# A change to a kernel

A Trainium2 kernel in raw Bass. Each change is traced through the code before it is run; then its result is given, and at the end why.

## The inputs

From the reference program:

~~~python
D_MODEL = 1024
BATCH = 1
SEQ = 1024
DEPTH = 1
CHUNK = 64
HEAD_DIM = 64
D_MIX = D_MODEL
DA = 3 * D_MIX // 8
DC = D_MIX // 4
DB = D_MIX - DA - DC
HA = DA // HEAD_DIM
HB = DB // HEAD_DIM
CONV_K = 4
LORA_W = 64
LORA_A = 64
LORA_G = 128
LORA_V = 32
RWKV_SIZES = (DB, DB, DB, LORA_W, LORA_A, LORA_G)
RWKV_COLS = sum(RWKV_SIZES)
S5_GC = 16
S5_G = DC // S5_GC
S5_P = 64
IN_SIZES = (DA, DA, DA, HA, HA, RWKV_COLS, DC)
IN_COLS = sum(IN_SIZES)
N_GROUPS = 4
EXPERTS_PER_GROUP = 8
N_EXPERTS = N_GROUPS * EXPERTS_PER_GROUP
TOP_K = 2
D_EXPERT = D_MODEL // 2
ROW_BLOCK = 128
NORM_EPS = 1e-6
HEAD_NORM_EPS = 1e-5
RWKV_GN_EPS = 64e-5
L2_EPS = 1e-12
IN_SPLITS = [int(s) for s in np.cumsum(IN_SIZES)[:-1]]
RWKV_SPLITS = [int(s) for s in np.cumsum(RWKV_SIZES)[:-1]]
kernel_name = 'hybrid_mlstm_rwkv7_s5_hmoe_adaln'
~~~

The reference program's inputs, by name, type and shape:

~~~text
x: float32 [1, 1024, 1024]
c: float32 [1, 1024]
ada_w: float32 [1, 1024, 6144]
ada_b: float32 [1, 6144]
norm_mix: float32 [1, 1024]
norm_ffn: float32 [1, 1024]
norm_final: float32 [1024]
w_in: float32 [1, 1024, 2828]
w_out: float32 [1, 1024, 1024]
mlstm_conv_w: float32 [1, 4, 384]
mlstm_conv_b: float32 [1, 384]
mlstm_w_q: float32 [1, 6, 64, 64]
mlstm_w_k: float32 [1, 6, 64, 64]
mlstm_b_i: float32 [1, 6]
mlstm_b_f: float32 [1, 6]
mlstm_norm_w: float32 [1, 384]
rwkv_mu: float32 [1, 1408]
rwkv_w0: float32 [1, 384]
rwkv_w_up: float32 [1, 64, 384]
rwkv_a0: float32 [1, 384]
rwkv_a_up: float32 [1, 64, 384]
rwkv_g_up: float32 [1, 128, 384]
rwkv_k_k: float32 [1, 384]
rwkv_k_a: float32 [1, 384]
rwkv_r_k: float32 [1, 6, 64]
rwkv_ln_w: float32 [1, 384]
rwkv_ln_b: float32 [1, 384]
rwkv_v0: float32 [0, 384]
rwkv_v_dn: float32 [0, 384, 32]
rwkv_v_up: float32 [0, 32, 384]
s5_a_re: float32 [1, 16, 64]
s5_a_im: float32 [1, 16, 64]
s5_log_dt: float32 [1, 16]
s5_b_re: float32 [1, 16, 64, 16]
s5_b_im: float32 [1, 16, 64, 16]
s5_c_re: float32 [1, 16, 16, 64]
s5_c_im: float32 [1, 16, 16, 64]
s5_d: float32 [1, 256]
s5_glu_w: float32 [1, 256, 256]
s5_glu_b: float32 [1, 256]
moe_w_rg: float32 [1, 1024, 4]
moe_b_rg: float32 [1, 4]
moe_w_re: float32 [1, 1024, 32]
moe_b_re: float32 [1, 32]
moe_w1: float32 [1, 32, 1024, 512]
moe_w3: float32 [1, 32, 1024, 512]
moe_w2: float32 [1, 32, 512, 1024]
~~~

## The kernel

This version passes the check below. Parts that the changes do not touch are left out, as marked.

~~~python
from contextlib import ExitStack, contextmanager
import numpy as np
import concourse.bass as bass
from concourse import mybir
F32 = mybir.dt.float32
I32 = mybir.dt.int32
ALU = mybir.AluOpType
ACT = mybir.ActivationFunctionType
AX = mybir.AxisListType
P = 128
D = 1024
S = 1024
KT = D // P
NT = S // P
HD = 64
DA, DB, DC = 384, 384, 256
HA, HB = DA // HD, DB // HD
QA = DA // P
# ... lines 19 to 23 left out
QS = G5 // 2
J5, M5 = 8, S // 8
NG, EPG, NE = 4, 8, 32
# ... lines 27 to 55 left out
class Chain:
    def __init__(self, eng, sem):
        self.eng, self.sem, self.n = eng, sem, 0
    def add(self, ins):
        ins.then_inc(self.sem, 1)
        self.n += 1
    def sync(self):
        if self.n:
            self.eng.wait_ge(self.sem, self.n)
    def link(self, ins):
        self.add(ins)
        self.sync()
# ... lines 68 to 70 left out
    def sem(name):
        taken.append(nc.alloc_semaphore(name))
        return taken[-1]
# ... lines 74 to 88 left out
    ps, hT = t["ps"], t["hT"]
    with ExitStack() as ctx:
        sb = lambda n, s, d=F32: ctx.enter_context(nc.sbuf_tensor(n, s, d))
        sem = ctx.enter_context(phase_semaphores(nc))
# ... lines 93 to 96 left out
        mod = sb("n1_mod", [P, 2, KT])
        ss = sb("n1_ss", [P, NT])
        rstd = sb("n1_rstd", [P, NT])
        const_in, x_in = sem("n1_const_in"), [sem(f"n1_x_in{i}") for i in range(4)]
        w_in = [sem(f"n1_ada_in{n}") for n in range(4)]
        cond_tanh, cond_ready, padded = sem("n1_cond_tanh"), sem("n1_cond_ready"), sem("n1_padded")
        sums_ready, var_ready, root_ready = sem("n1_sums"), sem("n1_var"), sem("n1_root")
        h_ready, tr_done, tr_taken = sem("n1_h_ready"), sem("n1_tr_done"), sem("n1_tr_taken")
        row_done, row_taken = sem("n1_row_done"), sem("n1_row_taken")
# ... lines 106 to 211 left out
    ps = t["ps"]
    with ExitStack() as ctx:
        sb = lambda n, s, d=F32: ctx.enter_context(nc.sbuf_tensor(n, s, d))
        sem = ctx.enter_context(phase_semaphores(nc))
# ... lines 216 to 229 left out
        turn = sb("pa_turn", [P, 2, QS, M5])
        tmp = sb("pa_tmp", [P, 2, QS * (J5 + 1) * GC])
# ... lines 232 to 238 left out
        small_in, pads = sem("pa_small_in"), sem("pa_pads")
# ... lines 240 to 246 left out
        yt_done, yt_taken, dve_c = sem("pa_yt_done"), sem("pa_yt_taken"), sem("pa_dve")
# ... lines 248 to 470 left out
                mm, tr, ident = nc.tensor.matmul, nc.tensor.transpose, t["ident"][:, :]
# ... lines 472 to 557 left out
def phase_b(nc, t, io):
    ps = t["ps"]
    pB, at, bt, bonus, ec = t["pB"], t["a_til"], t["b_hat"], t["bonus"], t["chunk_decay"]
    with ExitStack() as ctx:
        sb = lambda n, s, d=F32: ctx.enter_context(nc.sbuf_tensor(n, s, d, side="right"))
        sem = ctx.enter_context(phase_semaphores(nc))
# ... lines 564 to 569 left out
        small_in = sem("pb_small_in")
# ... lines 571 to 575 left out
        kk_ready, sq_ready, ss_done, ss_taken, root = (sem("pb_kk"), sem("pb_sq"), sem("pb_ss_done"),
                                                       sem("pb_ss_taken"), sem("pb_root"))
        rk_ready, bon_done, bon_taken, q_free = sem("pb_rk"), sem("pb_bon_done"), sem("pb_bon_taken"), sem("pb_q_free")
        dve_c = sem("pb_dve")
        H = VO // 2
# ... lines 581 to 757 left out
def phase_c(nc, t, io):
    ps = t["ps"]
    pB, at, bt = t["pB"], t["a_til"], t["b_hat"]
    with ExitStack() as ctx:
        sb = lambda n, s, d=F32: ctx.enter_context(nc.sbuf_tensor(n, s, d, side="right"))
        sem = ctx.enter_context(phase_semaphores(nc))
# ... lines 764 to 786 left out
        small_in, zeroed = sem("pc_small_in"), sem("pc_zeroed")
# ... lines 788 to 798 left out
        var_ready, root = sem("pc_var"), sem("pc_root")
# ... lines 800 to 802 left out
        dve_c, pool_c = sem("pc_dve"), sem("pc_pool")
# ... lines 804 to 819 left out
        with nc.Block() as block:
# ... lines 821 to 835 left out
            def _(pool):
# ... lines 837 to 839 left out
                qk = t["qk"]
# ... lines 841 to 850 left out
            def _(act):
# ... lines 852 to 866 left out
                def take_pow(i, s, h):
# ... lines 868 to 871 left out
                    src = pow_bank(h)[:, 0:(384 if two else 192)].rearrange("p (b h n) -> p b h n", h=3, n=HD)
# ... lines 873 to 929 left out
            def _(dve):
# ... lines 931 to 938 left out
                def moments(i):
                    yi, ov, vv, bc = out_views(i)
# ... lines 941 to 948 left out
                def out_scaled(i):
                    yi, ov, vv, bc = out_views(i)
# ... lines 951 to 974 left out
                def add(i, s, h):
                    hs = slice(3 * h, 3 * h + 3)
                    if s == 1:
                        dve.wait_ge(x_init, i + 1)
                    else:
                        dve.wait_ge(added[h], NAD * i + AD[s])
                    dve.wait_ge(st_done[h], NST * i + s + 1)
                    V.tensor_tensor(X[:, i % 2, hs, :], X[:, i % 2, hs, :], heads3(sum_bank(h)), ALU.add
                                    ).then_inc(added[h], 1)
# ... lines 984 to 1016 left out
                    ch.add(V.tensor_copy(id2[chunk_rows[c], :], t["ident"][chunk_rows[c], chunk_rows[c]]))
# ... lines 1018 to 1066 left out
            def _(pe):
                mm, tr = nc.tensor.matmul, nc.tensor.transpose
                def turn(i):
                    n = slice(i * P, (i + 1) * P)
                    n1 = slice(1 + i * P, 1 + (i + 1) * P)
                    if i:
                        pe.wait_ge(added[0], NAD * i)
                        pe.wait_ge(added[1], NAD * i)
                        pe.wait_ge(copied[0], NCP * i)
                    for b in range(3):
                        for q in range(QB):
                            src = (bt[:, q, n], pB[:, 3 + q, n1], pB[:, 6 + q, n1])[b]
                            last = tr(ps[b][:, q * P:(q + 1) * P], src, t["ident"][:, :])
                        last.then_inc(tr_done, 1)
# ... lines 1081 to 1207 left out
                pe.wait_ge(small_in, 48)
# ... lines 1209 to 1263 left out
def phase_d(nc, t, io):
    ps = t["ps"]
    pB, vo, qk = t["pB"], t["vo"], t["qk"]
    qT, tanhs = t["a_til"], t["b_hat"]
    WV = HD + 2
    G = NT * HA
    cst, wqk, nw = t["pd_cst"], t["pd_wqk"], t["pd_nw"]
    small_in = t["pd_small_in"]
    with ExitStack() as ctx:
        sb = lambda n, s, d=F32: ctx.enter_context(nc.sbuf_tensor(n, s, d, side="right"))
        sem = ctx.enter_context(phase_semaphores(nc))
        B = sb("pd_B", [P, QA, P])
        vaug = sb("pd_vaug", [P, NT, HA, WV])
        A4 = sb("pd_A4", [G, 4, P])
# ... lines 1278 to 1291 stand in the diff
        gt_done, f_ready, f_exp, f_ln = sem("pd_gt_done"), sem("pd_f_ready"), sem("pd_f_exp"), sem("pd_f_ln")
        ends_ready, ends_done, mp_ready, mp_done = sem("pd_ends_ready"), sem("pd_ends_done"), sem("pd_mp_ready"), sem("pd_mp_done")
        m_ready, m_out, mb_in = sem("pd_m_ready"), sem("pd_m_out"), [sem(f"pd_mb_in{i}") for i in range(NT)]
# ... lines 1295 to 1298 left out
        masked, e_ready, sc_done, p_ready = sem("pd_masked"), sem("pd_e_ready"), sem("pd_sc_done"), sem("pd_p_ready")
        kt_done, kw_ready = sem("pd_kt_done"), sem("pd_kw_ready")
        it_done, ia_done, h_taken = sem("pd_it_done"), sem("pd_ia_done"), sem("pd_h_taken")
        c_done, c_ready = sem("pd_c_done"), sem("pd_c_ready")
        y_ready, yt_done, yt_taken = sem("pd_y_ready"), sem("pd_yt_done"), sem("pd_yt_taken")
        var_ready, root, y_late = sem("pd_var"), sem("pd_root"), sem("pd_y_late")
        o_ready, mean_ready, dev_ready, sq_ready, factor_ready = (sem("pd_o"), sem("pd_mean"), sem("pd_dev"), sem("pd_sq"),
                                                                  sem("pd_factor"))
        dve_c, pool_c = sem("pd_dve"), sem("pd_pool")
# ... lines 1308 to 1311 left out
        causal = cst[:, c0 + QA * P:c0 + (QA + 1) * P]
        ORDER = [0, 2, 4, 1, 3, 5]
        cx = pB[:, 3:6, 1:]
# ... lines 1315 to 1335 stand in the diff
                Q = nc.gpsimd
# ... lines 1337 to 1350 stand in the diff
                    ch.link(Q.tensor_tensor(num, num, bu(mom[:, 3, i, :]), ALU.mult))
                    pool.wait_ge(o_ready, 1)
                    Q.tensor_tensor(out_gate(i), out_gate(i), num, ALU.mult).then_inc(y_ready, 1)
# ... lines 1354 to 1357 left out
                for i in range(NT):
                    Q.tensor_copy(vaug[:, i, :, 0:HD], vo[:, i, 0:DA].rearrange("p (h n) -> p h n", h=HA)).then_inc(prep, 1)
# ... lines 1360 to 1373 left out
            def _(act):
                A = nc.scalar.activation
                def weights(i):
                    for n, h in enumerate(ORDER):
# ... lines 1378 to 1395 stand in the diff
                A(tanhs[:, 0, :], qk[:, 0, CONV_K - 1:], ACT.Tanh, scale=0.5).then_inc(cv_tanh, 1)
                act.wait_ge(b_done, 1)
                A(B[:, :, :].rearrange("p q n -> p (q n)"), ps[6][:, 0:DA], ACT.Copy, scale=0.5 * 0.0625).then_inc(b_taken, 1)
                act.wait_ge(f_ready, 1)
                A(fz[:, :], fz[:, :], ACT.Exp, scale=-1.0).then_inc(f_exp, 1)
                for q in range(1, QA):
                    A(tanhs[:, q, :], qk[:, q, CONV_K - 1:], ACT.Tanh, scale=0.5).then_inc(cv_tanh, 1)
                act.wait_ge(f_exp, 1)
                A(fz[:, :], fz[:, :], ACT.Ln, bias=1.0).then_inc(f_ln, 1)
# ... lines 1405 to 1407 left out
                A(A4[:, 1:4, :], A4[:, 1:4, :], ACT.Exp).then_inc(exps, 1)
                for g in range(4, 6):
                    take_q(g)
                act.wait_ge(gc_done, 1)
# ... lines 1412 to 1432 stand in the diff
                ch = Chain(dve, dve_c)
                V = nc.vector
                h6 = lambda a: a.rearrange("p (h n) -> p h n", h=HA)
                bcast = lambda a, n: a.unsqueeze(2).broadcast_to([P, HA, n])
# ... lines 1437 to 1444 left out
                def keys(i):
# ... lines 1446 to 1448 left out
                    V.tensor_tensor(h6(kw[:, i % 2, :]), h6(ps[7][:, 0:DA]), bcast(gcol[:, 3, i, :], HD), ALU.mult
                                    ).then_inc(kw_ready, 1)
                def scores(i):
                    for b in range(2):
                        dve.wait_ge(sc_done, 2 * i + b + 1)
                        dve.wait_ge(e_ready, 6 * i + 3 * b + 3)
                        if i:
                            dve.wait_ge(ia_done, i)
                        V.tensor_tensor(Pm[:, 3 * b:3 * b + 3, :], ps[2 + b][:, 0:DA].rearrange("p (h n) -> p h n", h=3),
                                        E[:, 3 * b:3 * b + 3, :], ALU.mult).then_inc(p_ready, 1)
                def state(i):
# ... lines 1460 to 1462 left out
                    ch.link(V.tensor_tensor(C[:, :, :], C[:, :, :], dec[:, :, i:i + 1].broadcast_to([P, QA, WV]), ALU.mult))
                    dve.wait_ge(c_done, i + 1)
                    V.tensor_tensor(C[:, :, :], C[:, :, :], ps[6][:, 0:QA * WV].rearrange("p (q n) -> p q n", q=QA), ALU.add
                                    ).then_inc(c_ready, 1)
# ... lines 1467 to 1476 stand in the diff
                    dve.wait_ge(h_taken, i + 1)
                    V.tensor_scalar(m[:, 1, :], h[:, :, HD + 1], 1.0 / HD, None, ALU.mult).then_inc(mean_ready, 1)
# ... lines 1479 to 1485 left out
                def spread(i):
                    m = mom[:, :, i, :]
                    dve.wait_ge(sq_ready, i + 1)
                    ch.link(V.tensor_reduce(m[:, 2, :], scr[:, i % 2, :, :], AX.X, ALU.add))
                    ch.add(V.scalar_tensor_tensor(m[:, 2, :], m[:, 2, :], 4.0 / HD, m[:, 4, :], ALU.mult, ALU.mult))
                def variance(g):
                    m = mom[:, 2, tiles(g), :]
                    ch.sync()
                    V.tensor_scalar(m, m, 4.0 * HEAD_EPS, None, ALU.add).then_inc(var_ready, 1)
                def factor(g):
                    n = tiles(g)
                    dve.wait_ge(root, g + 1)
# ... lines 1498 to 1504 stand in the diff
                    ch.link(V.tensor_tensor(num, num, bu(mom[:, 3, i, :]), ALU.mult))
                    dve.wait_ge(o_ready, 1)
                    V.tensor_tensor(out_gate(i), out_gate(i), num, ALU.mult).then_inc(y_late, 1)
                dve.wait_ge(small_in, 48)
# ... lines 1509 to 1512 left out
                V.scalar_tensor_tensor(fz[:, :], bc_[:, :], -1.0, bc_[:, :], ALU.mult, ALU.max).then_inc(f_ready, 1)
# ... lines 1514 to 1569 left out
            def _(pe):
                mm, tr = nc.tensor.matmul, nc.tensor.transpose
                ident = t["ident"]
                def keys(i):
                    if i:
                        pe.wait_ge(kw_ready, i)
# ... lines 1576 to 1578 left out
                def scores(i):
                    n = slice(i * P, (i + 1) * P)
                    for b in range(2):
                        if i:
                            pe.wait_ge(p_ready, 2 * (i - 1) + b + 1)
# ... lines 1584 to 1597 left out
                def state(i):
                    pe.wait_ge(kw_ready, i + 1)
# ... lines 1600 to 1605 left out
                def intra(i):
                    if i:
                        pe.wait_ge(h_taken, i)
                    for s, h in enumerate(ORDER):
                        pe.wait_ge(p_ready, 2 * i + s // 3 + 1)
                        last = mm(ps[4][:, h * WV:(h + 1) * WV], Pm[:, s, :], vaug[:, i, h, :], start=True, stop=True)
                    last.then_inc(ia_done, 1)
                def turn(i):
                    if i < POOL_Y:
# ... lines 1615 to 1626 stand in the diff
                pe.wait_ge(small_in, 48)
                for q in range(QA):
                    last = mm(ps[6][:, q * P:(q + 1) * P], wqk[:, 0, q, :], wqk[:, 1, q, :], start=True, stop=True)
# ... lines 1630 to 1639 left out
                mm(ps[1][0:HA, 0:2 * NT], by_head, ends[:, :, :].rearrange("p a i -> p (a i)"), start=True, stop=True
                   ).then_inc(ends_done, 1)
# ... lines 1642 to 1647 stand in the diff
                for k in range(4):
                    last = tr(ps[6][:, k * G:(k + 1) * G], A4[:, k, :], ident[0:G, 0:G])
# ... lines 1650 to 1657 left out
                for i in range(NT):
                    inter(i)
# ... lines 1660 to 1674 stand in the diff
def w2_slot(t, u):
    return t["wout"][:, :, :].rearrange("p (s k) n -> p s (k n)", s=2)[:, u, :]
def load_w13(eng, io, t, u, expert, c):
    n = slice(c * (W13 // CHUNKS), (c + 1) * (W13 // CHUNKS))
    src = io["moe_w13"][bass.ds(expert, 1), :, :].rearrange("e p n -> (e p) n")
    eng.dma_start(w13_slot(t, u)[:, n], src[:, n]).then_inc(t["w13_in"][u][c], 16)
def load_w2(eng, io, t, u, expert):
    eng.dma_start(w2_slot(t, u), io["moe_w2"][bass.ds(expert, 1), :, :].rearrange("e p n -> (e p) n")).then_inc(t["w2_in"][u], 16)
def gather_block(pool, io, t, u, units, index):
    pool.indirect_dma_start(out=t["xg"][0:UT * units, u, :], out_offset=None, in_=io["h2"],
                            in_offset=bass.IndirectOffsetOnAxis(ap=index, axis=0)).then_inc(t["x_in"][u], 16)
def phase_e(nc, t, io):
    ps = t["ps"]
    mod, x1 = t["mod2"], t["x1"]
    with ExitStack() as ctx:
        sb = lambda n, s, d=F32: ctx.enter_context(nc.sbuf_tensor(n, s, d, side="right"))
        sem = ctx.enter_context(phase_semaphores(nc))
        wr = sb("pe_wr", [P, KT, NG + NE])
        br = sb("pe_br", [P, NG + NE])
# ... lines 1694 to 1699 stand in the diff
        lg = sb("pe_lg", [P, NT, NG + NE])
        R = sb("pe_R", [P, 8, NT])
        g4 = sb("pe_g4", [P, 3, NT, NG])
# ... lines 1703 to 1709 left out
        wout_in, x_in = [sem(f"pe_wout{k}") for k in range(2)], [sem(f"pe_x_in{i}") for i in range(NT)]
        diag_ready, row_done, row_taken = sem("pe_diag_ready"), sem("pe_row_done"), sem("pe_row_taken")
        small_in, cst_in = sem("pe_small_in"), sem("pe_cst_in")
# ... lines 1713 to 1716 left out
        mix_done, x1_ready, mix_taken = sem("pe_mix_done"), sem("pe_x1_ready"), sem("pe_mix_taken")
        sq, var_ready, root, h2_ready = sem("pe_sq"), sem("pe_var"), sem("pe_root"), sem("pe_h2_ready")
        h2_out = [sem("pe_h2_out0"), sem("pe_h2_out1")]
        t_done, t_taken, lg_done = sem("pe_t_done"), sem("pe_t_taken"), sem("pe_lg_done")
# ... lines 1721 to 1730 left out
        flat = lambda a: a.rearrange("p a b -> p (a b)")
        hot_slot = [a.rearrange("p (a n) -> p a n", n=ROWS) for a in
# ... lines 1733 to 1744 stand in the diff
                wout = io["w_out"].rearrange("o (k p) n -> p (o k) n", p=P)
                x = io["x"].rearrange("b (i p) d -> p (b i) d", p=P)
# ... lines 1747 to 1760 stand in the diff
                for c in range(CHUNKS):
                    load_w13(sp, io, t, 1, 1, c)
                for u in range(2):
# ... lines 1764 to 1769 stand in the diff
                for u in range(2):
                    gather_block(nc.gpsimd, io, t, u, UPB[0], t["tab"][:, 0, u:u + 1])
            @block.scalar
            def _(act):
                A = nc.scalar.activation
                for n in range(8):
                    act.wait_ge(row_done, n + 1)
                    if n < 6:
                        A(mod[:, n // 2, (n % 2) * 512:(n % 2) * 512 + 512], ps[2 + n % 2][:, :], ACT.Copy).then_inc(row_taken, 1)
                    else:
                        for g in (2 * n - 12, 2 * n - 11):
# ... lines 1781 to 1800 stand in the diff
                A(R[:, 5, :], R[:, 5, :], ACT.Exp).then_inc(x_done, 1)
            @block.vector
            def _(dve):
                ch = Chain(dve, dve_c)
                V = nc.vector
                L = lambda *a: ch.link(V.tensor_tensor(*a))
                def select(lo, hi):
                    n, i = hi - lo, slice(lo, hi)
                    b3 = lambda a, m: a.unsqueeze(2).broadcast_to([P, n, m])
                    r3 = lambda a, m: a.unsqueeze(1).broadcast_to([P, n, m])
                    lg4, lg32 = lg[:, i, 0:NG], lg[:, i, NG:]
                    em, oh1, oh2, hits = (e32[:, k, i, :] for k in range(4))
                    own, off, out = g4[:, 0, i, :], g4[:, 1, i, :], g4[:, 2, i, :]
                    top, m1, m2 = R[:, 0, i], R[:, 2, i], R[:, 3, i]
                    def first_largest(oh, src, m):
                        ch.link(V.tensor_reduce(m, src, AX.X, ALU.max))
                        L(oh, src, b3(m, NE), ALU.is_equal)
                        L(oh, oh, r3(w32, NE), ALU.mult)
                        ch.link(V.tensor_reduce(R[:, 7, i], oh, AX.X, ALU.max))
                        L(oh, oh, b3(R[:, 7, i], NE), ALU.is_equal)
                    ch.link(V.tensor_reduce(top, lg4, AX.X, ALU.max))
                    ch.add(V.tensor_tensor(off, lg4, b3(top, NG), ALU.subtract))
                    L(own, lg4, b3(top, NG), ALU.is_equal)
                    L(own, own, r3(w4, NG), ALU.mult)
                    ch.link(V.tensor_reduce(top, own, AX.X, ALU.max))
                    L(own, own, b3(top, NG), ALU.is_equal)
                    ch.link(V.tensor_scalar(out, own, -1.0, BIG, ALU.add, ALU.mult))
                    for j in range(lo, hi):
                        ch.add(V.tensor_tensor(e32[:, 0, j, :].rearrange("p (g e) -> p g e", g=NG),
                                               lg[:, j, NG:].rearrange("p (g e) -> p g e", g=NG),
                                               g4[:, 2, j, :].unsqueeze(2).broadcast_to([P, NG, EPG]), ALU.add))
                    ch.sync()
                    first_largest(oh1, em, m1)
                    ch.link(V.scalar_tensor_tensor(em, oh1, -3 * BIG, em, ALU.mult, ALU.add))
                    first_largest(oh2, em, m2)
                    ch.add(V.tensor_tensor(R[:, 5, i], m2, m1, ALU.subtract))
                    L(hits, oh1, oh2, ALU.add)
                    for j in range(lo, hi):
                        L(cum[:, j + 1, :], cum[:, j, :], e32[:, 3, j, :], ALU.add)
# ... lines 1840 to 1848 left out
                for n in range(8):
                    if n >= 2:
                        dve.wait_ge(row_done, n - 1)
                    V.tensor_tensor(diag[:, n % 2, :].rearrange("p (k n) -> p k n", k=4),
                                    t["ident"][:, :].unsqueeze(1).broadcast_to([P, 4, P]),
                                    mc[:, 4 * n:4 * n + 4].unsqueeze(2).broadcast_to([P, 4, P]), ALU.mult
                                    ).then_inc(diag_ready, 1)
# ... lines 1856 to 1875 stand in the diff
                        dve.wait_ge(h2_out[i % 2], 16 * (i // 2))
                        dve.wait_ge(t_done, 2 * (i - 1))
# ... lines 1878 to 1890 stand in the diff
                dve.wait_ge(rank_done, 1)
                cnt = ps[1][:, 0:NE]
                many, rank, room, start, more, extra, extra_end, shift, turn_ = (cb[:, k, :] for k in range(9))
                rest = slice(2, NE)
# ... lines 1895 to 1974 left out
            def _(pe):
                def turn(i):
                    pe.wait_ge(h2_ready, i + 1)
                    for g in range(2):
                        if i:
                            pe.wait_ge(t_taken, 2 * (i - 1) + g + 1)
                        for k in range(4):
                            last = nc.tensor.transpose(ps[4 + g][:, k * P:(k + 1) * P],
                                                       h2[:, i % 2, (4 * g + k) * P:(4 * g + k + 1) * P], t["ident"][:, :])
                        last.then_inc(t_done, 1)
                def logits(i):
                    pe.wait_ge(t_taken, 2 * (i + 1))
                    for k in range(KT):
                        last = nc.tensor.matmul(ps[6 + i % 2][:, 0:NG + NE], hT[:, i % 2, k, :], wr[:, k, :],
                                                start=(k == 0), stop=(k == KT - 1))
                    last.then_inc(lg_done, 1)
                def mix(i, hf):
                    if i == 0:
# ... lines 1993 to 2001 stand in the diff
                        nc.tensor.matmul(ps[3][:, :], t["ident"][:, :], cst[:, 0:512], start=True, stop=True)
                pe.wait_ge(cst_in, 16)
                for n in range(8):
                    pe.wait_ge(diag_ready, n + 1)
                    if n >= 2:
                        pe.wait_ge(row_taken, n - 1)
                    nc.tensor.matmul(ps[2 + n % 2][:, :], ones, diag[:, n % 2, :], start=True, stop=True
# ... lines 2009 to 2025 stand in the diff
                pe.wait_ge(cum_ready, 1)
                ranks = ps[0][:, 0:NT * NE]
# ... lines 2028 to 2048 left out
def phase_moe(nc, t, io):
    ps = t["ps"]
    KF = DE // P
    DQ = D // 4
    FIRST = 2 * UPB[0]
    with ExitStack() as ctx:
        sb = lambda n, s, d=F32: ctx.enter_context(nc.sbuf_tensor(n, s, d))
        sem = ctx.enter_context(phase_semaphores(nc))
# ... lines 2057 to 2065 left out
        t_done, t_taken = sem("mo_t_done"), sem("mo_t_taken")
# ... lines 2067 to 2069 left out
        ident, blk, xg = t["ident"], t["blk"], t["xg"]
        w13_in, w2_in, x_in = t["w13_in"], t["w2_in"], t["x_in"]
# ... lines 2072 to 2075 left out
        y_bank = ps[7][:, 0:DQ]
# ... lines 2077 to 2089 left out
        with nc.Block() as block:
# ... lines 2091 to 2116 left out
            def _(pool):
                def gather(r, u):
                    rows = UT * UPB[u]
                    pool.wait_ge(t_done, 2 * (2 * r + u) + 2)
                    nc.gpsimd.tensor_copy(token_id[0:rows, u:u + 1], t["tab"][0:rows, u, bass.ds(r + 2, 1)]).then_inc(token_ready, 1)
                    pool.wait_ge(token_ready, 2 * r + u + 1)
                    pool.sem_inc(held, 1)
                    gather_block(nc.gpsimd, io, t, u, UPB[u], token_id[0:rows, u:u + 1])
                def store(x):
                    for i in range(x.units):
                        pool.wait_ge(y_taken, x.n + i + 1)
                        pool.sem_inc(held, 1)
# ... lines 2129 to 2152 left out
                pool.sem_inc(all_written, 1)
            @block.scalar
            def _(act):
# ... lines 2156 to 2160 left out
                def tokens(x, g):
                    n = UT * x.units
                    act.wait_ge(t_done, 2 * x.b + g + 1)
                    A(xT[:, x.u, 4 * g:4 * g + 4, 0:n], x_bank[:, 0:4 * n].rearrange("p (k n) -> p k n", k=4),
                      ACT.Copy).then_inc(t_taken, 1)
# ... lines 2166 to 2228 left out
            def _(pe):
                mm, tr = nc.tensor.matmul, nc.tensor.transpose
# ... lines 2231 to 2246 left out
                def turn(x):
                    for i in range(x.units):
                        pe.wait_ge(hh_ready, x.n + i + 1)
                        last = tr(ps[6][:, i * P:(i + 1) * P], hh[:, i, :], ident[:, :])
                    last.then_inc(hT_done, 1)
# ... lines 2252 to 2301 left out
def phase_out(nc, t, io):
    x1 = t["x1"]
    with ExitStack() as ctx:
        sb = lambda n, s, d=F32: ctx.enter_context(nc.sbuf_tensor(n, s, d))
        sem = ctx.enter_context(phase_semaphores(nc))
# ... lines 2307 to 2309 left out
        ss = sb("po_ss", [P, 3, NT])
        nf_in, y_in = sem("po_nf_in"), [sem(f"po_y_in{i}") for i in range(NT)]
        x2_ready, sq, var_ready, root, o_ready, out_done = (sem("po_x2"), sem("po_sqs"), sem("po_var"), sem("po_root"),
# ... lines 2313 to 2315 left out
        with nc.Block() as block:
            @block.sync
            def _(sp):
                sp.dma_start(nf[:, :], io["rows_norm"]).then_inc(nf_in, 16)
                for i in range(NT):
                    sp.wait_ge(o_ready, i + 1)
                    sp.dma_start(out[:, i, :], x1[:, i, :]).then_inc(out_done, 16)
# ... lines 2323 to 2332 left out
            def _(act):
                for i in range(NT):
# ... lines 2335 to 2337 left out
                    nc.scalar.activation(sq_out[:, :], x1[:, i, :], ACT.Square, accum_out=ss[:, 0, i:i + 1]).then_inc(sq, 1)
                    act.wait_ge(var_ready, i + 1)
                    nc.scalar.activation(ss[:, 1, i:i + 1], ss[:, 1, i:i + 1], ACT.Sqrt).then_inc(root, 1)
            @block.vector
            def _(dve):
                ch = Chain(dve, dve_c)
                V = nc.vector
                def variance(i):
                    dve.wait_ge(sq, i + 1)
                    V.tensor_scalar(ss[:, 1, i:i + 1], ss[:, 0, i:i + 1], 1.0 / D, NORM_EPS, ALU.mult, ALU.add
                                    ).then_inc(var_ready, 1)
                def finish(i):
                    dve.wait_ge(root, i + 1)
# ... lines 2351 to 2368 left out
def build_program(nc, io):
# ... lines 2370 to 2372 left out
    with ExitStack() as ctx:
        def put(stack, name, shape, dtype=F32, side="left"):
            t[name] = stack.enter_context(nc.sbuf_tensor(name, shape, dtype, side=side))
# ... lines 2376 to 2378 left out
        with ExitStack() as late, ExitStack() as mix:
# ... lines 2380 to 2383 left out
            with ExitStack() as heads:
                with ExitStack() as norm, phase_semaphores(nc) as sem:
# ... lines 2386 to 2390 left out
                    part = lambda a, k, n: t["big"][:, a:a + k * n].rearrange("p (k n) -> p k n", k=k)
# ... lines 2392 to 2401 left out
                put(heads, "pd_cst", [P, MLSTM_COLS])
                put(heads, "pd_wqk", [P, 2, QA, P])
                put(heads, "pd_nw", [P, DA])
# ... lines 2405 to 2412 stand in the diff
            put(late, "pos", [P, 2 * NT], I32, side="right")
            put(late, "blk", [1, NBLK + 4], I32, side="right")
            put(late, "tab", [UT * UPB[0], 2, NV], I32, side="right")
            put(late, "xg", [UT * UPB[0], 2, D], side="right")
# ... lines 2417 to 2430 left out
    def put(name, v):
        lo, hi = COLS[name]
        cols[:v.shape[0], lo:hi] = v
# ... lines 2434 to 2523 left out
    arrays, io = {}, {}
# ... lines 2525 to 2527 left out
        io[name] = nc.dram_tensor(f"in_{name}", a.shape, mybir.dt.from_np(a.dtype), kind="ExternalInput").ap()
# ... lines 2529 to 2532 left out
~~~

## The check

Each version is built for the chip and then run in the instruction-level simulator with its race detector on. The run must end, and the outputs must be finite and agree with the reference within bounds. A version can fail by a data race, a semaphore race, a deadlock, NaN or inf, wrong values, a read of memory that it has not written, or a refusal by the build. The simulator fills memory that was never written with NaN and refuses most reads of bytes that still belong to an earlier tile. The race detector takes semaphore waits and drains, with what follows from them, as order. Queue order serves between TensorE's matmuls and transposes, except in the row-tile case below; on another engine it does not order a compute instruction's write after an earlier compute instruction's read, whatever the distance. It also counts as data races, when nothing orders them, two engines on one PSUM bank and 32-partition quadrant, reads included; two matmuls from different row tiles of one tiling mode into one bank and quadrant; and two Pool instructions in which different Q7 cores both read or both write the same 16 partitions, the cores being counted from each operand's start partition. A wait on an engine's compute instruction covers its earlier compute instructions. Most reads of SBUF or PSUM bytes last written under another tensor's name are refused, padding included.

## Change 1, to the kernel above

~~~diff
--- before.py
+++ after.py
@@ -1278,14 +1278,14 @@
         fz, bc_, M = sb("pd_fz", [G, P]), sb("pd_b", [G, P]), sb("pd_M", [G, P])
         ends, mp, mpc, dec8 = sb("pd_ends", [G, 2, NT]), sb("pd_mp", [HA, NT + 1]), sb("pd_mpc", [G, NT + 1]), sb("pd_dec8", [G, NT])
         tot = sb("pd_tot", [HA, 2 * NT])
-        Mb = sb("pd_Mb", [P, NT, HA, P])
+        Mb = sb("pd_Mb", [P, 4, HA, P])
         gcol = sb("pd_gcol", [P, 4, NT, HA])
         dec = sb("pd_dec", [P, QA, NT])
         E = sb("pd_E", [P, HA, P])
         Pm = sb("pd_P", [P, HA, P])
         kw = sb("pd_kw", [P, 2, DA])
         C = sb("pd_C", [P, QA, WV])
-        hb = sb("pd_h", [P, NT, HA, WV])
+        h_last = sb("pd_h", [P, HA, WV])
         scr = sb("pd_scr", [P, 2, HA, HD])
         mom = sb("pd_mom", [P, 5, NT, HA])
         prep, v_ready = sem("pd_prep"), sem("pd_v_ready")
@@ -1315,21 +1315,31 @@
         ov = vo[:, :, DA:2 * DA]
         head_rows = lambda h: slice(64 * (h % 2), 64 * (h % 2) + 64)
         m_rows = io["m_rows"]
+        parts_at, parts_done, parts_taken = sem("pd_parts_w"), sem("pd_parts_done"), sem("pd_parts_taken")
+        w_part = pB[:, 6:11, 0:D]
+        part_bank = ps[0]
+        LOOP_PARTS = [[3 * (i // 2) + 1, 3 * (i // 2) + 2] if i % 2 == 0 else [3 * (i // 2) + 3] for i in range(NT)]
+        LAST_PARTS = range(LOOP_PARTS[-1][-1] + 1, 2 * NT)
+        by_tile = tanhs.rearrange("p q n -> p (q n)")[:, 0:(NT - 1) * HA * WV].rearrange("p (i h n) -> p i h n", h=HA, n=WV)
+        h_of = lambda i: by_tile[:, i, :, :] if i < NT - 1 else h_last[:, :, :]
         GROUPS = [(0, 1, 2), (3, 4, 5), (6,), (7,)]
         POOL_Y = 6
-        it_bank, y_bank = (ps[5], ps[1]), (ps[0], ps[7])
+        it_bank, y_bank = (ps[5], ps[1]), lambda i: ps[7] if i < 2 or i % 2 else ps[2]
         tiles = lambda g: slice(GROUPS[g][0], GROUPS[g][-1] + 1)
         bu = lambda a: a.unsqueeze(2).broadcast_to([P, HA, HD])
         out_gate = lambda i: ov[:, i, :].rearrange("p (h n) -> p h n", h=HA)
         with nc.Block() as block:
             @block.sync
             def _(sp):
+                sp.dma_start(w_part, io["w_out"].rearrange("o (k p) n -> p (o k) n", p=P)[:, 3:KT, :]).then_inc(parts_at, 16)
                 sp.wait_ge(m_ready, 1)
                 sp.dma_start(m_rows, M[:, :]).then_inc(m_out, 16)
                 sp.wait_ge(m_out, 16)
                 for i in range(NT):
                     src = m_rows[i * HA:(i + 1) * HA, :].rearrange("(o h) n -> o (h n)", o=1).broadcast_to([P, HA * P])
-                    sp.dma_start(Mb[:, i, :, :].rearrange("p h n -> p (h n)"), src).then_inc(mb_in[i], 16)
+                    if i >= 4:
+                        sp.wait_ge(e_ready, HA * (i - 3))
+                    sp.dma_start(Mb[:, i % 4, :, :].rearrange("p h n -> p (h n)"), src).then_inc(mb_in[i], 16)
             @block.gpsimd
             def _(pool):
                 ch = Chain(pool, pool_c)
@@ -1337,14 +1347,14 @@
                 def mask(i):
                     pool.wait_ge(mb_in[i], 16)
                     for b in range(2):
-                        heads = Mb[:, i, b::2, :]
+                        heads = Mb[:, i % 4, b::2, :]
                         Q.tensor_tensor(heads, heads, causal.unsqueeze(1).broadcast_to([P, QA, P]), ALU.add).then_inc(masked, 1)
                 def deviation(i):
-                    num = hb[:, i, :, 0:HD]
+                    num = h_of(i)[:, :, 0:HD]
                     pool.wait_ge(mean_ready, i + 1)
                     Q.tensor_tensor(num, num, bu(mom[:, 1, i, :]), ALU.subtract).then_inc(dev_ready, 1)
                 def output(i):
-                    num = hb[:, i, :, 0:HD]
+                    num = h_of(i)[:, :, 0:HD]
                     pool.wait_ge(factor_ready, i // 3 + 1)
                     pool.wait_ge(sq_ready, i + 1)
                     pool.wait_ge(dev_ready, i + 1)
@@ -1378,18 +1388,22 @@
                         act.wait_ge(masked, 2 * i + n // 3 + 1)
                         if i:
                             act.wait_ge(p_ready, 2 * (i - 1) + n // 3 + 1)
-                        A(E[:, n, :], Mb[:, i, h, :], ACT.Exp, bias=gcol[:, 0, i, h:h + 1], scale=-1.0).then_inc(e_ready, 1)
+                        A(E[:, n, :], Mb[:, i % 4, h, :], ACT.Exp, bias=gcol[:, 0, i, h:h + 1], scale=-1.0).then_inc(e_ready, 1)
                 def take_q(g):
                     q, hf = divmod(g, 2)
                     act.wait_ge(qk_done, g + 1)
                     A(qT[:, q, hf * 512:hf * 512 + 512], ps[2 + g % 4][:, :], ACT.Copy).then_inc(qk_taken, 1)
                 def take_y(i):
                     act.wait_ge(yt_done, i + 1)
-                    A(qk[:, 0:QA, i * P:(i + 1) * P], y_bank[i % 2][:, 0:DA].rearrange("p (q n) -> p q n", q=QA), ACT.Copy
+                    A(qk[:, 0:QA, i * P:(i + 1) * P], y_bank(i)[:, 0:DA].rearrange("p (q n) -> p q n", q=QA), ACT.Copy
                       ).then_inc(yt_taken, 1)
+                def take_part(g):
+                    i, hf = divmod(g, 2)
+                    act.wait_ge(parts_done, g + 1)
+                    A(t["x1"][:, i, hf * 512:hf * 512 + 512], part_bank, ACT.Copy).then_inc(parts_taken, 1)
                 def square(i):
                     act.wait_ge(dev_ready, i + 1)
-                    A(scr[:, i % 2, :, :], hb[:, i, :, 0:HD], ACT.Square).then_inc(sq_ready, 1)
+                    A(scr[:, i % 2, :, :], h_of(i)[:, :, 0:HD], ACT.Square).then_inc(sq_ready, 1)
                 def roots(g):
                     act.wait_ge(var_ready, g + 1)
                     A(mom[:, 2, tiles(g), :], mom[:, 2, tiles(g), :], ACT.Sqrt).then_inc(root, 1)
@@ -1412,21 +1426,28 @@
                 A(gcol[:, :, :, :].rearrange("p k i h -> p (k i h)"), ps[6][:, 0:4 * G], ACT.Copy).then_inc(gc_taken, 1)
                 act.wait_ge(gc_done, 2)
                 A(dec[:, :, :].rearrange("p q i -> p (q i)"), ps[1][:, 2 * P:2 * P + QA * NT], ACT.Copy).then_inc(gc_taken, 1)
+                take_part(0)
                 act.wait_ge(gc_taken, 1)
                 weights(0)
                 for i in range(NT):
                     if i + 1 < NT:
                         weights(i + 1)
+                    take_part(LOOP_PARTS[i][0])
                     if i in (3, 6, 7):
                         roots((3, 6, 7).index(i))
                     square(i)
+                    for g in LOOP_PARTS[i][1:]:
+                        take_part(g)
                     if i == 6:
                         take_y(0)
                         take_y(1)
                     if i == 7:
                         take_y(2)
                 roots(3)
+                late = list(LAST_PARTS)
                 for i in range(3, NT):
+                    if late:
+                        take_part(late.pop(0))
                     take_y(i)
             @block.vector
             def _(dve):
@@ -1467,10 +1488,10 @@
                 def inter(i):
                     dve.wait_ge(it_done, i + 1)
                     for e in range(2):
-                        ch.add(V.tensor_tensor(hb[:, i, e::2, :], it_bank[e][:, 0:QA * WV].rearrange("p (q n) -> p q n", q=QA),
+                        ch.add(V.tensor_tensor(h_of(i)[:, e::2, :], it_bank[e][:, 0:QA * WV].rearrange("p (q n) -> p q n", q=QA),
                                                gcol[:, 1, i, e::2].unsqueeze(2).broadcast_to([P, QA, WV]), ALU.mult))
                 def moments(i):
-                    h, m = hb[:, i, :, :], mom[:, :, i, :]
+                    h, m = h_of(i), mom[:, :, i, :]
                     dve.wait_ge(ia_done, i + 1)
                     ch.sync()
                     V.tensor_tensor(h, h, h6(ps[4][:, 0:HA * WV]), ALU.add).then_inc(h_taken, 1)
@@ -1498,7 +1519,7 @@
                     ch.link(V.reciprocal(mom[:, 3, n, :], mom[:, 2, n, :]))
                     V.tensor_tensor(mom[:, 3, n, :], mom[:, 3, n, :], mom[:, 0, n, :], ALU.mult).then_inc(factor_ready, 1)
                 def output(i):
-                    num = hb[:, i, :, 0:HD]
+                    num = h_of(i)[:, :, 0:HD]
                     dve.wait_ge(factor_ready, i - 6 + 3)
                     dve.wait_ge(dev_ready, i + 1)
                     dve.wait_ge(sq_ready, i + 1)
@@ -1615,12 +1636,26 @@
                         pe.wait_ge(y_ready, i + 1)
                     else:
                         pe.wait_ge(y_late, i - POOL_Y + 1)
-                    if i >= 2:
-                        pe.wait_ge(yt_taken, i - 1)
-                    pe.wait_ge(kw_ready, NT)
+                    if i == 0:
+                        pe.wait_ge(kw_ready, NT)
+                    elif i == 2:
+                        pe.wait_ge(p_ready, 2 * NT)
+                    else:
+                        pe.wait_ge(yt_taken, max(1, i - 1))
                     for q in range(QA):
-                        last = tr(y_bank[i % 2][:, q * P:(q + 1) * P], ov[:, i, q * P:(q + 1) * P], ident[:, :])
+                        last = tr(y_bank(i)[:, q * P:(q + 1) * P], ov[:, i, q * P:(q + 1) * P], ident[:, :])
                     last.then_inc(yt_done, 1)
+                def part(g):
+                    i, hf = divmod(g, 2)
+                    if g == 0:
+                        pe.wait_ge(parts_at, 16)
+                        pe.wait_ge(f_ready, 1)
+                    else:
+                        pe.wait_ge(parts_taken, g)
+                    for k in range(3, KT):
+                        last = mm(part_bank, mix_lhs(t, k, i), w_part[:, k - 3, hf * 512:hf * 512 + 512],
+                                  start=(k == 3), stop=(k == KT - 1))
+                    last.then_inc(parts_done, 1)
                 for k in range(2):
                     last = tr(ps[0][0:G, k * P:(k + 1) * P], t["gates"][:, k, :, :].rearrange("p i h -> p (i h)"), ident[:, :])
                 last.then_inc(gt_done, 1)
@@ -1642,6 +1677,7 @@
                 keys(0)
                 pe.wait_ge(mp_ready, 1)
                 mm(ps[1][0:G, P:P + NT], pair_rows, mp[:, 0:NT], start=True, stop=True).then_inc(mp_done, 1)
+                part(0)
                 pe.wait_ge(qk_taken, 2 * QA)
                 scores(0)
                 pe.wait_ge(exps, 1)
@@ -1660,15 +1696,27 @@
                     state(i)
                     if i + 1 < NT:
                         keys(i + 1)
+                    part(LOOP_PARTS[i][0])
                     intra(i)
                     if i + 1 < NT:
                         scores(i + 1)
+                    for g in LOOP_PARTS[i][1:]:
+                        part(g)
                     if i == 6:
                         turn(0)
                         turn(1)
                 turn(2)
+                late = list(LAST_PARTS)
                 for i in range(3, NT):
+                    if late:
+                        part(late.pop(0))
                     turn(i)
+def mix_lhs(t, k, i):
+    if k < 3:
+        return t["qk"][:, k, i * P:(i + 1) * P]
+    if k < 6:
+        return t["pB"][:, k - 3, 1 + i * P:1 + (i + 1) * P]
+    return t["ycT"][:, k - 6, i * P:(i + 1) * P]
 def w13_slot(t, u):
     a = (1 - u) * W13_STEP
     return t["big"][:, a:a + W13]
@@ -1694,6 +1742,8 @@
         diag = sb("pe_diag", [P, 2, 512])
         cst = sb("pe_cst", [P, ROUTE_COLS])
         tmp = sb("pe_tmp", [P, 2, D])
+        xr = sb("pe_xr", [P, 3, D])
+        u_ready, pool_c = sem("pe_u_ready"), sem("pe_pool")
         h2 = sb("pe_h2", [P, 2, D])
         hT = sb("pe_hT", [P, 2, KT, P])
         ss = sb("pe_ss", [P, 3, NT])
@@ -1733,12 +1783,6 @@
                     (flat(tmp[:, :, :])[:, 0:NT * ROWS], hT[:, :, :, :].rearrange("p u k n -> p (u k n)")[:, 0:NT * ROWS])]
         early_slot = flat(tmp[:, :, :])[:, 0:2 * NT * UT * UPB[0]].rearrange("p (a n) -> p a n", n=UT * UPB[0])
         hot_round = flat(diag[:, :, :])[:, 0:2 * NT * NV].rearrange("p (a n) -> p a n", n=NV)
-        def lhs(k, i):
-            if k < 3:
-                return t["qk"][:, k, i * P:(i + 1) * P]
-            if k < 6:
-                return t["pB"][:, k - 3, 1 + i * P:1 + (i + 1) * P]
-            return t["ycT"][:, k - 6, i * P:(i + 1) * P]
         with nc.Block() as block:
             @block.sync
             def _(sp):
@@ -1747,14 +1791,17 @@
                 sp.dma_start(cst[:, :], io["route_cst"]).then_inc(cst_in, 16)
                 for hf in range(2):
                     n = slice(hf * 512, hf * 512 + 512)
-                    sp.dma_start(t["wout"][:, :, n], wout[:, :, n]).then_inc(wout_in[hf], 16)
-                for i in range(NT):
-                    sp.dma_start(x1[:, i, :], x[:, i, :]).then_inc(x_in[i], 16)
+                    sp.dma_start(t["wout"][:, 0:3, n], wout[:, 0:3, n]).then_inc(wout_in[hf], 16)
+                for i in range(3):
+                    sp.dma_start(xr[:, i, :], x[:, i, :]).then_inc(x_in[i], 16)
                 sp.dma_start(wr[:, :, :], io["w_router"].rearrange("(k p) n -> p k n", p=P)).then_inc(small_in, 16)
                 sp.dma_start(br[:, :], io["rows_router"]).then_inc(small_in, 16)
                 for c in range(CHUNKS):
                     load_w13(sp, io, t, 0, 0, c)
                 for i in range(NT):
+                    if i + 3 < NT:
+                        sp.wait_ge(u_ready, i + 1)
+                        sp.dma_start(xr[:, i % 3, :], x[:, i + 3, :]).then_inc(x_in[i + 3], 16)
                     sp.wait_ge(h2_ready, i + 1)
                     sp.dma_start(io["h2"][i * P:(i + 1) * P, :], h2[:, i % 2, :]).then_inc(h2_out[i % 2], 16)
                 sp.wait_ge(mix_done, 2 * NT)
@@ -1764,6 +1811,12 @@
                     load_w2(sp, io, t, u, u)
             @block.gpsimd
             def _(pool):
+                ch = Chain(pool, pool_c)
+                pool.wait_ge(row_taken, 2)
+                for i in range(NT):
+                    ch.link(nc.gpsimd.tensor_tensor(x1[:, i, :], x1[:, i, :], mod[:, 0, :], ALU.mult))
+                    pool.wait_ge(x_in[i], 16)
+                    nc.gpsimd.tensor_tensor(x1[:, i, :], x1[:, i, :], xr[:, i % 3, :], ALU.add).then_inc(u_ready, 1)
                 pool.wait_ge(early_tab, 1)
                 for u in range(2):
                     pool.wait_ge(h2_out[u], 16 * (NT // 2))
@@ -1781,20 +1834,21 @@
                             r = slice(UT * g, UT * g + UT)
                             last = A(t["gate2"][r, :], ps[2 + n % 2][r, g % 2 * 256:g % 2 * 256 + 256], ACT.Copy)
                         last.then_inc(row_taken, 1)
-                for i in range(NT + 1):
+                for i in range(NT + 2):
+                    if 1 <= i <= NT:
+                        act.wait_ge(var_ready, i)
+                        A(ss[:, 1, i - 1:i], ss[:, 1, i - 1:i], ACT.Sqrt).then_inc(root, 1)
                     if i < NT:
                         act.wait_ge(x1_ready, i + 1)
                         if i:
                             act.wait_ge(sq, i)
                         A(tmp[:, 1, :], x1[:, i, :], ACT.Square, accum_out=ss[:, 0, i:i + 1]).then_inc(sq, 1)
-                        act.wait_ge(var_ready, i + 1)
-                        A(ss[:, 1, i:i + 1], ss[:, 1, i:i + 1], ACT.Sqrt).then_inc(root, 1)
-                    if i:
+                    if i >= 2:
                         for g in range(2):
-                            act.wait_ge(t_done, 2 * (i - 1) + g + 1)
-                            if i >= 3:
-                                act.wait_ge(lg_done, i - 2)
-                            A(hT[:, (i - 1) % 2, 4 * g:4 * g + 4, :], ps[4 + g][:, :].rearrange("p (k n) -> p k n", k=4),
+                            act.wait_ge(t_done, 2 * (i - 2) + g + 1)
+                            if i >= 4:
+                                act.wait_ge(lg_done, i - 3)
+                            A(hT[:, (i - 2) % 2, 4 * g:4 * g + 4, :], ps[4 + g][:, :].rearrange("p (k n) -> p k n", k=4),
                               ACT.Copy).then_inc(t_taken, 1)
                 act.wait_ge(x_ready, 1)
                 A(g4[:, 1, :, :], g4[:, 1, :, :], ACT.Exp).then_inc(x_done, 1)
@@ -1856,20 +1910,18 @@
                 dve.wait_ge(small_in, 32)
                 dve.wait_ge(cst_in, 16)
                 dve.wait_ge(row_taken, 8)
-                for i in range(NT):
-                    for hf in range(2):
-                        n = slice(hf * 512, hf * 512 + 512)
-                        dve.wait_ge(mix_done, 2 * i + hf + 1)
-                        V.tensor_tensor(tmp[:, 0, n], ps[hf][:, :], mod[:, 0, n], ALU.mult).then_inc(mix_taken, 1)
-                        dve.wait_ge(mix_taken, 2 * i + hf + 1)
-                        if hf == 0:
-                            dve.wait_ge(x_in[i], 16)
-                        ch.add(V.tensor_tensor(x1[:, i, n], x1[:, i, n], tmp[:, 0, n], ALU.add))
-                    ch.sync()
-                    dve.sem_inc(x1_ready, 1)
+                def mixed(i, hf):
+                    n = slice(hf * 512, hf * 512 + 512)
+                    dve.wait_ge(mix_done, 2 * i + hf + 1)
+                    V.tensor_tensor(tmp[:, 0, n], ps[hf][:, :], mod[:, 0, n], ALU.mult).then_inc(mix_taken, 1)
+                    dve.wait_ge(mix_taken, 2 * i + hf + 1)
+                    dve.wait_ge(u_ready, i + 1)
+                    ch.add(V.tensor_tensor(x1[:, i, n], x1[:, i, n], tmp[:, 0, n], ALU.add))
+                def variance(i):
                     dve.wait_ge(sq, i + 1)
                     V.tensor_scalar(ss[:, 1, i:i + 1], ss[:, 0, i:i + 1], 1.0 / D, NORM_EPS, ALU.mult, ALU.add
                                     ).then_inc(var_ready, 1)
+                def normed(i):
                     dve.wait_ge(root, i + 1)
                     ch.link(V.reciprocal(ss[:, 2, i:i + 1], ss[:, 1, i:i + 1]))
                     if i >= 2:
@@ -1878,13 +1930,28 @@
                     ch.link(V.scalar_tensor_tensor(h2[:, i % 2, :], x1[:, i, :], ss[:, 2, i:i + 1], mod[:, 2, :],
                                                    ALU.mult, ALU.mult))
                     V.tensor_tensor(h2[:, i % 2, :], h2[:, i % 2, :], mod[:, 1, :], ALU.add).then_inc(h2_ready, 1)
+                def scored(i):
+                    dve.wait_ge(lg_done, i + 1)
+                    ch.link(V.tensor_tensor(lg[:, i, :], ps[6 + i % 2][:, 0:NG + NE], br[:, :], ALU.add))
+                for i in range(NT):
+                    mixed(i, 0)
                     if i:
-                        dve.wait_ge(lg_done, i)
-                        ch.link(V.tensor_tensor(lg[:, i - 1, :], ps[6 + (i - 1) % 2][:, 0:NG + NE], br[:, :], ALU.add))
-                    if i in (4, NT - 1):
-                        select(*((0, 4) if i == 4 else (4, NT - 1)))
-                dve.wait_ge(lg_done, NT)
-                ch.link(V.tensor_tensor(lg[:, NT - 1, :], ps[6 + (NT - 1) % 2][:, 0:NG + NE], br[:, :], ALU.add))
+                        variance(i - 1)
+                    mixed(i, 1)
+                    ch.sync()
+                    dve.sem_inc(x1_ready, 1)
+                    if i:
+                        normed(i - 1)
+                    if i >= 3:
+                        scored(i - 3)
+                    if i == 6:
+                        select(0, 4)
+                variance(NT - 1)
+                normed(NT - 1)
+                scored(NT - 3)
+                scored(NT - 2)
+                select(4, NT - 1)
+                scored(NT - 1)
                 select(NT - 1, NT)
                 dve.sem_inc(cum_ready, 1)
                 dve.sem_inc(x_ready, 1)
@@ -1993,9 +2060,9 @@
                         pe.wait_ge(wout_in[hf], 16)
                     if i:
                         pe.wait_ge(mix_taken, 2 * (i - 1) + hf + 1)
-                    for k in range(KT):
-                        last = nc.tensor.matmul(ps[hf][:, :], lhs(k, i), t["wout"][:, k, hf * 512:hf * 512 + 512],
-                                                start=(k == 0), stop=(k == KT - 1))
+                    for k in range(3):
+                        last = nc.tensor.matmul(ps[hf][:, :], mix_lhs(t, k, i), t["wout"][:, k, hf * 512:hf * 512 + 512],
+                                                start=(k == 0), stop=(k == 2))
                     last.then_inc(mix_done, 1)
                 def keep_clock(n):
                     for _ in range(n):
@@ -2009,17 +2076,19 @@
                                      ).then_inc(row_done, 1)
                 for i in range(NT):
                     mix(i, 0)
+                    if i == 3:
+                        pe.wait_ge(small_in, 32)
+                    if i >= 3:
+                        logits(i - 3)
+                    mix(i, 1)
                     if i >= 2:
-                        logits(i - 2)
-                    mix(i, 1)
-                    if i == 1:
-                        pe.wait_ge(small_in, 32)
-                    if i:
-                        turn(i - 1)
+                        turn(i - 2)
+                logits(NT - 3)
                 pe.wait_ge(row_taken, 8)
+                keep_clock(2)
+                turn(NT - 2)
+                logits(NT - 2)
                 keep_clock(3)
-                logits(NT - 2)
-                keep_clock(1)
                 turn(NT - 1)
                 logits(NT - 1)
                 keep_clock(5)
@@ -2405,8 +2474,8 @@
                 with phase_semaphores(nc) as sem:
                     t["pd_small_in"] = sem("pd_small_in")
                     phase_c(nc, t, io)
+                    put(late, "x1", [P, NT, D], side="right")
                     phase_d(nc, t, io)
-            put(late, "x1", [P, NT, D], side="right")
             put(late, "mod2", [P, 3, D], side="right")
             put(late, "gate2", [P, D // 4], side="right")
             put(late, "wts", [P, 2, NT], side="right")
~~~

### Trace

1. Hunks in order.
- Phase D tiles: `Mb` shrinks to 4 slots, and `hb` becomes `h_last` [P,HA,WV].
- Phase D setup: adds semaphores `parts_at/done/taken`, `w_part` = pB rows 6:11, `part_bank` = ps[0], and `by_tile` inside `tanhs`. `y_bank(i)` is now ps[7] or ps[2]. SP loads `w_part` and recycles Mb slots.
- Pool, ACT and DVE: indices move to `Mb[:, i % 4]` and `h_of(i)`. ACT gains `take_part`.
- PE: gains `part`, new waits in `turn`, and a module-level `mix_lhs`.
- Phase E: adds `xr`, `u_ready` and `pool_c`. `wout` loads only k 0:3, and Pool computes x1*mod + x. ACT, DVE and PE are re-pipelined one or two tiles later.
- `build_program`: x1 is allocated before phase D.

2. Are all 16 half tiles produced? LOOP_PARTS gives [1,2],[3],[4,5],[6],[7,8],[9],[10,11],[12]. Part 0 comes first and LAST_PARTS is 13..15, popped at i=3,4,5 on both PE and ACT. PE waits `parts_taken, g` before rewriting ps[0], and ACT waits `parts_done, g + 1`. Every half of x1 is written under its own name.

3. Does `by_tile` fit, and is `tanhs` dead by then? 7*6*66 = 2772 of 3072 columns. DVE's first write into it follows `it_done, 1`. PE's `inter(0)` follows `pe.wait_ge(qk_taken, 2 * QA)`, so every projection into `qT` has been taken. Those projections consume the convolution result built from `tanhs`. The lines that build it are left out; the printed chain gives no conflict.

4. Mb recycling. The load for i=4 waits `e_ready` 6, which is all six reads of tile 0. For i=5 it waits 12, and for i=7 it waits 24 (weights(3)). Slot i%4 is free each time. Could Pool stall in `mask(i)` before a `deviation` that ACT needs? Pool's loop order is left out, so the printed lines show no cycle.

5. Phase D banks. turn(0) on ps[7] waits `kw_ready` 8, DVE's last read of ps[7]. turn(1) waits `yt_taken` 1. turn(2) on ps[2] waits `p_ready` 16, DVE's last score read. turn(3) waits 2, turn(4) waits 3 and turn(7) waits 6, each covering the last reader of its bank. At i=6 PE runs part(10), intra(6), scores(7), part(11), turn(0), turn(1). ACT runs weights(7), take_part(10), roots(1), square(6), take_part(11), take_y(0), take_y(1). Each ACT step's PE source stands earlier on PE, so the two advance. ps[0] first held the gates; part(0) waits `f_ready` and comes after `mp_ready`. Whether an input-gate read follows these is in left-out lines.

6. Phase E arithmetic. Pool forms part*mod0, links, then adds xr. DVE adds ps*mod0 after `u_ready`. The sum is x + mod0*(k 0..2 plus k 3..7), as before. xr slot i%3 is reloaded for tile i+3 after `u_ready, i + 1`. Pool touches only SBUF. `load_w2` rewrites wout behind `mix_done, 2 * NT`.

7. Phase E progress. DVE at i=1: mixed(1,0), variance(0) on sq 1, mixed(1,1), x1_ready 2, normed(0) on root 1. ACT at i=1 takes var_ready 1 first, so root 1 arrives. At i=3 PE does mix(3,0), logits(0) on t_taken 2 (given by ACT at i=2), mix(3,1), turn(1). DVE then has lg_done 1 for scored(0). At i=8 ACT does only var_ready 8 and the copies of tile 6, and at i=9 those of tile 7. No cycle appears.

8. hT slots: ACT at i=4 writes hT[0] for tile 2 after `lg_done, 1`, and at i=9 writes hT[1] for tile 7 after lg_done 6, which is logits(5). h2 slots: normed(i) waits `t_done, 2*(i-1)` and h2_out. Both are covered.

9. Logit banks ps[6 + i%2]: logits(i) overwrites what scored(i-2) reads. `logits` waits only `t_taken, 2 * (i + 1)`; what else orders it?
- logits(2), at PE i=5, follows mix(5,0), which waits mix_taken 9 = mixed(4,0). DVE issues scored(0) at i=3, earlier, so it is covered.
- logits(4), at i=7, follows mix_taken 13 = mixed(6,0); scored(2) was at i=5.
- logits(5) follows the loop. t_taken 12 comes from ACT at i=7, behind var_ready 7 = variance(6), after mixed(7,0). scored(3) was at DVE i=6 and is covered.
- logits(6) needs t_taken 14 from ACT at i=8, behind var_ready 8 = variance(7), after the DVE loop with scored(4). Covered.

10. logits(7) writes ps[7], which scored(5) reads. The DVE tail is variance(7), normed(7), scored(5), scored(6). The PE tail is turn(6), logits(6), keep_clock(3), turn(7), logits(7). turn(7) waits `h2_ready` 8, incremented by the last instruction of normed(7), which stands before scored(5). It also waits t_taken 13 and 14, from ACT i=8, behind var_ready 8, earlier still. logits(7) waits t_taken 16. ACT at i=9 has no var_ready wait, since `1 <= i <= NT` excludes 9, and only waits t_done 15 and 16 and lg_done 6. The first two come from PE turn(7), and lg_done 6 is PE's own logits(5). Nothing on PE or ACT waits on a DVE event later than h2_ready 8.

11. Can anything else close it? `row_taken, 8` is an early event. keep_clock writes ps[3] and is plain PE work. scored(5) ends in a `ch.link` on DVE's own semaphore, which PE never waits on in the printed code. The old order had scored(5) at DVE i=6, ahead of the h2_ready that released the last turn. The new tail moves it behind normed(7) and adds no wait. PE may therefore write ps[7][:, 0:36] while DVE still reads it. The Trainium skill's PSUM page says two engines on one bank and quadrant must be semaphore-guarded.

12. Weighing: one unordered pair stands on every schedule, DVE's read of ps[7] in scored(5) against PE's write in logits(7). In time DVE probably reads first, so values could be right, but for this pair the detector takes only waits and drains, with what follows from them, as order. The space growth in phase D (32 KiB for x1 against about 23 KiB saved) and Pool's mask order rest on left-out lines and rank lower. The forecast is a data race in phase E on PSUM bank 7.

Verdict before the run: it fails with a data race (chance of passing: 7 in 100).

### Result

The version failed with a data race.

~~~text
PsumBankConflict: PSUM bank conflict (core 0): PE WRITE(bank) and the earlier DVE READ(bank) both use PSUM bank 7, partitions 0-31, and nothing orders them: the earlier instruction is DVE instruction #1000 and engine PE is only synchronized with DVE instructions through #999.
Prior Instruction I-8685 : DVE TensorTensor wait:S[pe_lg_done]>=6 out=[dt.float32@pe_lg_set+180:[[288, 128], [1, 36]]] in=[dt.float32@bank_set+3584:[[4096, 128], [1, 36]], dt.float32@pe_br_set:[[36, 128], [1, 36]]] op=AluOpType.add  update:S[pe_dve]++1
Current Instruction I-9132 :  PE Matmult wait:S[pe_t_taken]>=16 out=[dt.float32@bank_set+3584:[[4096, 128], [1, 36]]] in=[dt.float32@pe_wr_set:[[288, 128], [1, 36]], dt.float32@pe_hT_set+1024:[[2048, 128], [1, 128]]] start_tensor_calc=True stop_tensor_calc=False tile_size=(128, 128) tile_position=(0, 0) 
~~~

## Trying a fix

Step 10 found it. DVE #1000, the `TensorTensor` waiting `pe_lg_done` 6, is `scored(5)`; PE's `Matmult` waiting `pe_t_taken` 16 is `logits(7)` on bank 7. PE's order ends at #999, `h2_ready` 8, so a read that stands before `normed(7)` is covered.

~~~diff
--- before.py
+++ after.py
@@ -1948,6 +1948,6 @@
                         select(0, 4)
                 variance(NT - 1)
+                scored(NT - 3)
                 normed(NT - 1)
-                scored(NT - 3)
                 scored(NT - 2)
                 select(4, NT - 1)
~~~

`turn(7)` waits `h2_ready` 8, which now follows `scored(5)`, so `logits(7)` is ordered after the bank 7 read. The new risk is a cycle: `scored(5)` needs `lg_done` 6, hence `t_taken` 12 and `h2_ready` 6, all independent of `normed(7)`. `scored(4)` stays ahead of `var_ready` 8, which covers bank 6. No space or count changes; a later fault hidden behind this one, in left-out routing or expert lines, is the main doubt. Chance of passing: 88 in 100.

The patched version passed the check.

The pass confirms that `scored(5)` ahead of `normed(7)` puts the bank 7 read ahead of `h2_ready` 8, and that no other fault was hidden behind it in the check; the patched version was not run on a chip. The patch cures the fault. It gives up only the freedom of `normed(7)` to run before `scored(5)`, which waits for `logits(5)`, and keeps the rest of the change.

## Why change 1 failed

The rule that decides the case is the check's: two engines on one PSUM bank and quadrant need an order made of waits or drains, with what follows from them, and the order in which they probably run in time does not count. The PSUM page of the Trainium skill agrees and asks for guarding by bank and quadrant. Before the change, lg row 5 was added at i=6, so `h2_ready` 8 covered its read.

The missing order is real on a chip too, and an overlap would raise `PSUM_COLLISION`. But the transposes of tile 7 and ACT's copies lie between `h2_ready` 8 and the write, so DVE would likely read first. Harm is unclear, and was not tried.

The trace in hindsight. Step 10 decided it, and step 11 closed the remaining ways out. One sentence in step 10 is too wide: "Nothing on PE or ACT waits on a DVE event later than h2_ready 8". ACT later has `act.wait_ge(x_ready, 1)` and PE `pe.wait_ge(cum_ready, 1)`, both DVE events after `normed(7)`. The statement holds up to `logits(7)`, which is all the finding needs. The bank cover in step 9 holds when recounted. Steps 3, 4, 5 and 12 left doubts on left-out lines: `tanhs` reuse, Pool's mask order, a late reader of ps[0], and space. The pass of the patched version settles these for the check, since it differs from the failing one only in where `scored(NT - 3)` stands.

To carry over. When a software pipeline is re-staged, recheck in its drained tail each PSUM bank's last reader: a wait that the next writer passes must cover that read, directly or through other waits, because loop waits such as `mix_taken` may no longer cover it there.
